# A change to a kernel

A Trainium2 kernel in raw Bass. Each change is traced through the code before it is run; then its result is given, and at the end why.

## The inputs

From the reference program:

~~~python
D_MODEL = 2048
BATCH = 1
SEQ = 512
DEPTH = 1
DEC_BATCH = 8
DEC_SEQ = 4
PAST_LEN = 4096
PAGE_SIZE = 128
D_RNN = D_MODEL // 2
RNN_HEADS = 8
RNN_HEAD_DIM = D_RNN // RNN_HEADS
RNN_CONV_W = 4
LRU_C = 8.0
D_CONV = D_MODEL // 2
CONV_W = 31
N_KEYS = 128
N_EXPERTS = N_KEYS * N_KEYS
PEER_HEADS = 8
PEER_TOPK = 16
D_KEY = 256
D_HALF = D_KEY // 2
PEER_BLOCK = 128
EPS = 1e-6
IN_COLS = 2 * D_RNN + 2 * D_CONV + 2 * D_MODEL
kernel_name = 'hawk_conformer_peer_hybrid_step'
_drawn_inputs = setup_inputs
def setup_inputs(seed: int = 0) -> dict:
    key = jax.random.key(seed)
    ks = jax.random.split(key, 32)
    nrm = jax.random.normal
    f32 = jnp.float32
    u_lam = jax.random.uniform(ks[10], (DEPTH, D_RNN), f32, 0.9, 0.999)
    sig_lam = u_lam ** (1.0 / LRU_C)
    lam = jnp.log(sig_lam) - jnp.log1p(-sig_lam)
    return {
        'x_prompt': nrm(ks[0], (BATCH, SEQ, D_MODEL), f32),
        'x_sample': nrm(ks[1], (DEC_BATCH, DEC_SEQ, D_MODEL), f32),
        'state_rnn_conv': nrm(ks[2], (DEPTH, DEC_BATCH, RNN_CONV_W - 1, D_RNN), f32),
        'state_rnn_h': 0.5 * nrm(ks[3], (DEPTH, DEC_BATCH, D_RNN), f32),
        'state_cm_conv': 0.5 * nrm(ks[4], (DEPTH, DEC_BATCH, CONV_W - 1, D_CONV), f32),
        'g_mix': 1.0 + 0.02 * nrm(ks[5], (DEPTH, D_MODEL), f32),
        'w_in': nrm(ks[6], (DEPTH, D_MODEL, IN_COLS), f32) * D_MODEL ** -0.5,
        'w_rconv': nrm(ks[7], (DEPTH, RNN_CONV_W, D_RNN), f32) * RNN_CONV_W ** -0.5,
        'b_rconv': 0.01 * nrm(ks[8], (DEPTH, D_RNN), f32),
        'w_r': nrm(ks[9], (DEPTH, RNN_HEADS, RNN_HEAD_DIM, RNN_HEAD_DIM), f32) * RNN_HEAD_DIM ** -0.5,
        'b_r': 0.01 * nrm(ks[11], (DEPTH, D_RNN), f32),
        'w_i': nrm(ks[12], (DEPTH, RNN_HEADS, RNN_HEAD_DIM, RNN_HEAD_DIM), f32) * RNN_HEAD_DIM ** -0.5,
        'b_i': 0.01 * nrm(ks[13], (DEPTH, D_RNN), f32),
        'lam': lam,
        'w_a': nrm(ks[14], (DEPTH, D_RNN, D_MODEL), f32) * D_RNN ** -0.5,
        'w_cconv': nrm(ks[15], (DEPTH, CONV_W, D_CONV), f32) * CONV_W ** -0.5,
        'b_cconv': 0.01 * nrm(ks[16], (DEPTH, D_CONV), f32),
        'ln_g': 1.0 + 0.02 * nrm(ks[17], (DEPTH, D_CONV), f32),
        'ln_b': 0.01 * nrm(ks[18], (DEPTH, D_CONV), f32),
        'w_b': nrm(ks[19], (DEPTH, D_CONV, D_MODEL), f32) * D_CONV ** -0.5,
        'w_out': nrm(ks[20], (DEPTH, D_MODEL, D_MODEL), f32) * D_MODEL ** -0.5,
        'g_ffn': 1.0 + 0.02 * nrm(ks[21], (DEPTH, D_MODEL), f32),
        'w_q': nrm(ks[22], (DEPTH, D_MODEL, PEER_HEADS * D_KEY), f32) * D_MODEL ** -0.5,
        'keys1': nrm(ks[23], (DEPTH, PEER_HEADS, N_KEYS, D_HALF), f32) * D_HALF ** -0.5,
        'keys2': nrm(ks[24], (DEPTH, PEER_HEADS, N_KEYS, D_HALF), f32) * D_HALF ** -0.5,
        'u_tab': nrm(ks[25], (DEPTH, N_EXPERTS, D_MODEL), f32) * D_MODEL ** -0.5,
        'v_tab': 0.25 * nrm(ks[26], (DEPTH, N_EXPERTS, D_MODEL), f32),
        'g_final': 1.0 + 0.02 * nrm(ks[27], (D_MODEL,), f32),
    }
def setup_inputs(seed=0):
    import zlib
    import numpy as np
    out = dict(_drawn_inputs(seed))
    spreads = {}
    factors = {'b_r': 21.518,
     'b_i': 8.0,
     'b_cconv': 4.781,
     'ln_g': 4.267,
     'ln_b': 7.125,
     'g_ffn': 3.164,
     'g_final': 7.938}
    for name, (base, spread) in spreads.items():
        noise = np.random.default_rng([zlib.crc32(name.encode()), seed]).standard_normal(out[name].shape)
        drawn = base * np.exp(spread * noise) if base else spread * noise
        out[name] = __import__('jax').numpy.asarray(drawn.astype(out[name].dtype))
    for name, factor in factors.items():
        out[name] = (out[name] * factor).astype(out[name].dtype)
    return out
~~~

## The kernel

This version passes the check below. Parts that the changes do not touch are left out, as marked.

~~~python
import concourse.bass as bass
from concourse import mybir
from contextlib import ExitStack
F32 = mybir.dt.float32
F32R = mybir.dt.float32r
I32 = mybir.dt.int32
U32 = mybir.dt.uint32
ALU = mybir.AluOpType
ACT = mybir.ActivationFunctionType
AX = mybir.AxisListType
P = 128
D = 2048
DC = D // P
CH = 1024
CC = CH // P
TP = 512
NB, NS = 8, 4
TS = NB * NS
T = TP + TS
TH = T // 2
TX = TP + P
NT = TX // P
RW, CW = 4, 31
RPAD = RW - 1 + NS
CPAD = CW - 1 + NS
RFLAT = RW - 1 + TP + NB * RPAD
CFLAT = CW - 1 + TP + NB * CPAD
SCAN = TP + NB * (NS + 1)
# ... lines 29 to 37 left out
NA, NBT = P + TS, 3 * P
COLS = (slice(NBT, T), slice(0, NBT))
WIDTH = (NA, NBT)
TILES = (slice(0, 2), slice(2, 5))
# ... lines 42 to 54 left out
PER_CHUNK = 20 + CW + 4
# ... lines 56 to 58 left out
PIECE = KP * P
R_WR, R_BR, R_BRG, R_BIG, R_LAM = 0, 4, 5, 6, 7
R_WC, R_BC, R_LNG, R_LNB, R_GM = 8, 39, 40, 41, 42
R_SRC, R_SH, R_N = 44, 68, 76
# ... lines 63 to 70 left out
class Steps:
    def __init__(self, eng, sem):
        self.eng, self.sem, self.base, self.n = eng, sem, 0, 0
    def mark(self, ins):
        ins.then_inc(self.sem, 1)
        self.n += 1
    def link(self, ins, alone=False):
        self.mark(ins)
# ... lines 79 to 81 left out
    def before(self, back):
        self.eng.wait_ge(self.sem, self.base + self.n + 1 - back)
# ... lines 84 to 91 left out
def hybrid_step(nc, x_prompt, x_sample, state_rnn_conv, state_rnn_h, state_cm_conv, g_mix, w_in,
# ... lines 93 to 106 left out
    with ExitStack() as ctx:
# ... lines 108 to 113 left out
        def region(at, n, dt=F32):
            regions.append(nc.alloc_sbuf_tensor_at(f"region{len(regions)}", [P, n], dt, offset=ARENA_AT + 4 * at))
            return regions[-1][:, :]
        o_w = 2 * DC * T
        o_2 = o_w + 8 * PIECE
        o_3 = o_2 + NT * D
# ... lines 120 to 123 left out
        xh = region(0, DC * T, F32R).rearrange("p (k t) -> p k t", t=T)
        xl = region(DC * T, DC * T, F32R).rearrange("p (k t) -> p k t", t=T)
        xh_f, xl_f = xh.bitcast(F32), xl.bitcast(F32)
        wlo_t = region(o_w, 4 * PIECE, F32R)
        whi_t = region(o_w + 4 * PIECE, 4 * PIECE, F32R)
        wlo = [wlo_t[:, s * PIECE:(s + 1) * PIECE] for s in range(4)]
        whi = [whi_t[:, s * PIECE:(s + 1) * PIECE] for s in range(4)]
        wraw = [region(o_w + s * PIECE, PIECE) for s in range(4)]
        wide = [wraw[s].rearrange("p (k n) -> p k n", n=2 * P) for s in range(4)]
        whi_f = [whi[s].bitcast(F32) for s in range(4)]
        junk = region(0, D)
        xp = region(DC * T, DC * T).rearrange("p (k t) -> p k t", t=T)
        reg_d = region(o_2, NT * D)
        reg_c = region(o_3, NT * D)
        xt = reg_c.rearrange("p (t d) -> p t d", d=D)
        o_h = o_2 + 9896
        reg_h = region(o_h, 2 * CC * T + CC * E_N)
        ha = reg_h[:, 0:CC * T].rearrange("p (c t) -> p c t", t=T)
        dc = reg_h[:, CC * T:2 * CC * T].rearrange("p (c t) -> p c t", t=T)
        ex = reg_h[:, 2 * CC * T:2 * CC * T + CC * E_N].rearrange("p (c e) -> p c e", e=E_N)
        o_u = o_h + CC * T
        o_b = o_2 + 3072
        xa = region(0, 2 * D).rearrange("p (t d) -> p t d", d=D)
        xna = region(2 * D, 2 * D).rearrange("p (t d) -> p t d", d=D)
# ... lines 148 to 154 stand in the diff
        xnb = region(o_b, 3 * D).rearrange("p (t d) -> p t d", d=D)
        junk_n = [region(3 * D, D), region(o_h, D)]
        u_a = [region(at, D) for at in (o_w + 4 * PIECE, o_w + 6 * PIECE, o_u)]
        v_a = [region(at, D) for at in (o_u + D, o_u + 2 * D)]
        u_b = [region(at, D) for at in (o_w + 4 * PIECE, o_w + 6 * PIECE, o_u, 2 * D)]
        v_b = [region(at, D) for at in (o_u + D, o_u + 2 * D, 3 * D, o_2)]
        xfb = [region(at, D) for at in (o_w, o_w + 2 * PIECE, o_h)]
        xf = [xa[:, 0, :], xa[:, 1, :], xfb[0], xfb[1], xfb[2]]
        gffn = [region(o_u + 2 * D, D), region(o_2, D)]
        gfin = region(o_h + D, D)
        assert o_h + 2 * D <= o_u and o_u + 3 * D <= o_k and o_b + 3 * D <= o_h
        def xn_tile(u):
            return xna[:, u >> 3, :] if u < UNITS_A else xnb[:, (u - UNITS_A) >> 3, :]
        def xnt(g, k):
            return xnta[:, k, :] if g == 0 else xntb[k // CC][:, k % CC, :]
        def scores(u):
# ... lines 171 to 173 left out
            return xp[:, 2 * h:2 * h + 2, t * P:(t + 1) * P]
        reg_k = region(o_k, 2048)
        reg_f = region(o_f, 2 * TX)
        reg_g = region(o_g, 1216)
        keysT = reg_k.rearrange("p (s h k) -> p s h k", s=2, h=HEADS)
        diag = reg_k.rearrange("p (k m) -> p k m", m=P)
        rows = reg_d[:, 0:CH]
        cmrows = reg_d[:, CH:3 * CH].rearrange("p (a n) -> p a n", a=2)
        krows = reg_d[:, 3 * CH:5 * CH].rearrange("p (s h d) -> p s h d", s=2, h=HEADS)
        at = [0]
        def cut(n):
            at[0] += n
            return reg_d[:, at[0] - n:at[0]]
        yg, ig = cut(T), cut(T)
        xcv, bb, hh, acc31, sums = cut(576), cut(SCAN), cut(SCAN), cut(TP), cut(TS)
        rg, th, t1, t2, cg = (cut(T) for _ in range(5))
        assert 3072 <= at[0] - 5 * T and at[0] == 6032
        xrpad, glupad, aa = cut(576), cut(816), cut(SCAN)
        cmT = cut(CC * NB * (CW - 1)).rearrange("p (c e) -> p c e", c=CC)
        assert at[0] <= o_h - o_2
        spare_gate = region(o_b + 3 * D, NBT)
        assert o_b + 3 * D + NBT <= o_h
        sg = [(reg_f[:, 0:NBT], reg_f[:, NBT:2 * NBT]), (reg_f[:, 2 * NBT:3 * NBT], spare_gate)]
        blockT = [reg_f[:, j * NBT:(j + 1) * NBT] for j in range(2)]
        atm = [0]
        reg_m = region(o_m, ARENA - o_m)
# ... lines 200 to 209 left out
        par = par_t.rearrange("p (c r) -> p c r", r=R_N)
# ... lines 211 to 252 left out
        xp_ready, xb_again = sem("xp_ready"), sem("xb_again")
# ... lines 254 to 260 left out
        cg_ready, glu_ready, dc_ready = sem("cg_ready"), sem("glu_ready"), sem("dc_ready")
# ... lines 262 to 301 left out
        def _(sp):
            for t in range(NT - 1):
                sp.dma_start(xt[:, t, :], x_prompt[0, t * P:(t + 1) * P, :]).then_inc(x_in[t], 16)
            for g in range(4):
                sp.dma_start(xt[g * TS:(g + 1) * TS, NT - 1, :], xs_rows).then_inc(x_in[NT - 1], 16)
            for r, src in [(R_WR, w_rconv[0]), (R_BR, b_rconv), (R_BRG, b_r), (R_BIG, b_i), (R_LAM, lam),
                           (R_WC, w_cconv[0]), (R_BC, b_cconv), (R_LNG, ln_g), (R_LNB, ln_b),
                           (R_GM, g_mix.rearrange("l (a n) -> (l a) n", n=CH)),
                           (R_SRC, state_rnn_conv.rearrange("l b j n -> (l b j) n")), (R_SH, state_rnn_h[0])]:
                sp.dma_start(rows[r:r + src.shape[0], :], src).then_inc(rows_in, 16)
            def piece(s, w, half, col, free):
                sp.wait_ge(*free)
                part(sp)
                cols = bass.ds(col, P) if not isinstance(col, int) else slice(col, col + P)
# ... lines 316 to 330 left out
            def columns(w, col, ks, frees, s0=0):
                for n, free in enumerate(frees):
                    sp.wait_ge(*free)
                    part(sp)
                    cols = bass.ds(col, 2 * P) if not isinstance(col, int) else slice(col, col + 2 * P)
# ... lines 336 to 366 left out
            def rows_of_b():
                sp.wait_ge(gb_done, 2 * DC + 1)
                for t in range(3):
                    sp.dma_start(xp[:, :, t * P:(t + 1) * P],
# ... lines 371 to 390 left out
            for n, (dst, t) in enumerate(((y_prompt[0, 3 * P:4 * P, :], 0), (xs_out, 1), (y_prompt[0, 0:P, :], 2),
                                          (y_prompt[0, P:2 * P, :], 3), (y_prompt[0, 2 * P:3 * P, :], 4))):
                sp.wait_ge(y_ready, n + 1)
                sp.dma_start(dst, xf[t][0:TS, :] if t == 1 else xf[t]).then_inc(out_p, 16)
            sp.wait_ge(out_p, 16 * NT)
        @block.gpsimd
        def _(pool):
            step = Steps(pool, pool_step)
            step.link(nc.gpsimd.memset(ones, 1.0))
            step.link(nc.gpsimd.memset(small[:, 64:65], EPS))
            step.link(nc.gpsimd.memset(mask, 0.0))
            step.link(nc.gpsimd.memset(sel_t, 0.0))
            step.link(nc.gpsimd.affine_select(out=ident, in_=ident, compare_op=ALU.not_equal, fill=1.0,
                                              base=0, pattern=[[-1, P]], channel_multiplier=1))
            for g in range(4):
                q = slice(g * TS, (g + 1) * TS)
                step.link(nc.gpsimd.memset(mask[q, g:g + 1], 1.0))
                step.link(nc.gpsimd.tensor_copy(sel[q, 1, 0:TS], ident[q, q]))
            step.link(nc.gpsimd.iota(iota_s, pattern=[[1, TOPK]], base=0, channel_multiplier=0,
                                     allow_small_or_imprecise_dtypes=True))
            step.link(nc.gpsimd.memset(xrpad[:, 0:RW - 1], 0.0))
            step.link(nc.gpsimd.memset(glupad[:, 0:CW - 1], 0.0))
            nc.gpsimd.memset(aa, 0.0).then_inc(const_ready, 1)
            cm = state_cm_conv.rearrange("l (a b) j n -> a (l b j) n", a=2)
            for a in range(2):
                pool.dma_start(cmrows[0:NB * (CW - 1) // 2, a, :], cm[a]).then_inc(cm_in, 16)
            pool.dma_start(krows[:, 0], keys1.rearrange("l h k d -> k (l h) d")).then_inc(keys_in, 16)
            pool.dma_start(krows[:, 1], keys2.rearrange("l h k d -> k (l h) d")).then_inc(keys_in, 16)
            def gather(rows_ap, slot, landed, idx, k):
                part(pool)
                pool.indirect_dma_start(out=slot, out_offset=None, in_=rows_ap,
                                        in_offset=bass.IndirectOffsetOnAxis(ap=idx[:, k:k + 1], axis=0)
# ... lines 423 to 429 left out
            pool.wait_ge(xp_ready, 5)
            pool.dma_start(xa[:, 0, :], x_prompt[0, NBT:TP, :]).then_inc(x_again, 16)
            for g in range(4):
                pool.dma_start(xa[g * TS:(g + 1) * TS, 1, :], xs_rows).then_inc(x_again, 16)
# ... lines 434 to 474 left out
        def _(act):
# ... lines 476 to 484 left out
            def root(n, tiles=slice(0, NT)):
# ... lines 486 to 493 left out
            for b in range(2):
                last = nc.scalar.activation(par[:, 4 * b:4 * b + 4, :],
# ... lines 496 to 499 left out
            for k in range(DC):
                act.wait_ge(xT_done, k + 1)
                nc.scalar.activation(xh[:, k, :], ps[:, k % 4, 0:T], ACT.Copy,
                                     scale=par[:, k % CC, R_GM + k // CC:R_GM + k // CC + 1]).then_inc(xT_act, 1)
# ... lines 504 to 520 left out
            aa_s = aa[:, TP:SCAN].rearrange("p (b j) -> p b j", j=NS + 1)
            def one(ap, c):
                return ap[:, c:c + 1] if isinstance(c, int) else ap[:, bass.ds(c, 1)]
            def channel_chunk(c, more):
# ... lines 525 to 529 left out
                nc.scalar.activation(xr_s[:, :, RW - 1:RPAD],
                                     halves[0][:, 1, TP - TH:TH].rearrange("p (b s) -> p b s", s=NS), ACT.Copy)
                nc.scalar.activation(xr_s[:, :, 0:RW - 1],
                                     par[:, c, R_SRC:R_SH].rearrange("p (b j) -> p b j", j=RW - 1),
# ... lines 534 to 540 left out
                nc.scalar.activation(rg, ps[:, 0, 0:T], ACT.Sigmoid, bias=par[:, c, R_BRG:R_BRG + 1]).then_inc(rg_ready, 1)
                act.wait_ge(igate_done, c + 2)
                nc.scalar.activation(ig, ps[:, 1, 0:T], ACT.Sigmoid, bias=par[:, c, R_BIG:R_BIG + 1]).then_inc(ig_ready, 1)
# ... lines 544 to 547 left out
                nc.scalar.activation(aa_s[:, :, 1:NS + 1], rg[:, TP:T].rearrange("p (b s) -> p b s", s=NS),
# ... lines 549 to 568 left out
            def norm_squares(g):
                for c in range(CC):
# ... lines 571 to 573 left out
                    nc.scalar.activation(sqb[c % 2][:, COLS[g]], dc[:, c, COLS[g]], ACT.Square).then_inc(sq_ready, 1)
            def norm_root(g):
                act.wait_ge(sq_used, g * CC + CC)
                nc.scalar.activation(rg[:, COLS[g]], bank(3)[:, 0:WIDTH[g]], ACT.Sqrt, bias=eps,
                                     scale=1.0 / CH).then_inc(sd_ready, 1)
            def norm_silu(g):
                for c in range(CC):
                    act.wait_ge(scaled, g * CC + c + 1)
                    nc.scalar.activation(silu[g][:, c, :], dc[:, c, COLS[g]], ACT.Silu, scale=par[:, c, R_LNG:R_LNG + 1],
                                         bias=par[:, c, R_LNB:R_LNB + 1]).then_inc(silu_ready, 1)
# ... lines 584 to 593 left out
            act.dma_start(cc_s[0, :, 0:CW - 1 - NS, :], state_cm_conv[0, :, NS:CW - 1, :]).then_inc(out_a, 16)
# ... lines 595 to 600 left out
            for b in range(NB):
                act.dma_start(cc_s[0, b, CW - 1 - NS:CW - 1, :],
                              rows_out[E_CCS + b * NS:E_CCS + (b + 1) * NS, :]).then_inc(out_a, 16)
# ... lines 604 to 615 left out
            def widen(g, j, src):
                if g == 0:
                    nc.scalar.activation(blockT[j][:, 0:P], src[:, 0:P], ACT.Copy)
                    return nc.scalar.activation(
                        blockT[j][:, P:2 * P].rearrange("p (g t) -> p g t", g=4),
                        src[:, P:NA].unsqueeze(1).to_broadcast([P, 4, TS]), ACT.Copy)
                return nc.scalar.activation(blockT[j], src[:, 0:NBT], ACT.Copy)
# ... lines 623 to 626 left out
            def square_rows(g):
                for j in range(2):
                    act.wait_ge(x1_ready[j], CC * (g + 1) + 1)
                if g == 1:
                    act.dma_start(x1_d.rearrange("p (k t) -> p k t", t=NBT), xp[:, :, 0:NBT]).then_inc(x1_out, 16)
                for t in range(TILES[g].start, TILES[g].stop):
# ... lines 633 to 635 left out
                    else:
                        nc.scalar.activation(junk_n[1].rearrange("p (k n) -> p k n", n=P), xp[:, :, (t - 2) * P:(t - 1) * P],
# ... lines 638 to 640 left out
            def channels_out(g):
                for k in range(0, DC, 2):
                    act.wait_ge(xT_done, DC * (g + 1) + k + 1)
                    nc.scalar.activation(xnt(g, k), bank(4 + k % 4)[:, 0:WIDTH[g]], ACT.Copy).then_inc(xT_act, 1)
            def head(g, h):
# ... lines 646 to 649 left out
                for j in range(2):
                    act.wait_ge(s_done[j], HEADS * g + h + 2)
                    if g == 0:
                        nc.scalar.activation(xp[:, 2 * h + j, NBT:TP], bank(2 + j)[:, 0:P], ACT.Copy).then_inc(s_read[j], 1)
                    else:
                        nc.scalar.activation(xp[:, 2 * h + j, 0:NBT], bank(2 + j)[:, 0:NBT], ACT.Copy).then_inc(s_read[j], 1)
# ... lines 656 to 673 left out
            def expert_steps(first, end):
                for p in range(first, end):
# ... lines 676 to 691 left out
            channels_out(0)
            act.wait_ge(out_a, 16 * (6 + NB))
# ... lines 694 to 700 left out
            for i in range(PAIRS):
                first, end = steps_branch(i)
                expert_steps(first, first + 4)
                gates(1, i)
                expert_steps(first + 4, end)
# ... lines 706 to 709 left out
            channels_out(1)
# ... lines 711 to 715 left out
            def final_squares(t):
                act.wait_ge(ssq_ready, 2 * NT + t)
                nc.scalar.activation(xp[:, :, 0:P], xf[t].rearrange("p (k n) -> p k n", n=P), ACT.Square,
                                     accum_out=ssq[:, t:t + 1]).then_inc(ssq_ready, 1)
            for u in range(UNITS_B):
# ... lines 721 to 724 left out
                if u == TIDY:
# ... lines 726 to 729 left out
                    root(4, slice(0, NT - 1))
# ... lines 731 to 733 left out
            root(5, slice(NT - 1, NT))
        @block.vector
        def _(dve):
# ... lines 737 to 740 left out
            step = Steps(dve, dve_step)
            mark, link = step.mark, step.link
            stt, tt, ts_ = nc.vector.scalar_tensor_tensor, nc.vector.tensor_tensor, nc.vector.tensor_scalar
            dve.wait_ge(rms_sqrt, 1)
            link(nc.vector.reciprocal(rstd, rstd))
            for t in range(NT):
                ts_(xt[:, t, :], xt[:, t, :], rstd[:, t:t + 1], None, ALU.mult).then_inc(xn_ready, 1)
            for k in range(DC):
                dve.wait_ge(xT_act, k + 1)
                stt(out=xl[:, k, :], in0=ps[:, k % 4, 0:T],
                    scalar=par[:, k % CC, R_GM + k // CC:R_GM + k // CC + 1], in1=xh_f[:, k, :],
                    op0=ALU.mult, op1=ALU.subtract).then_inc(xT_dve, 1)
            dve.wait_ge(staged_read, 1)
            lam_c = par[:, :, R_LAM]
            stt(out=sp_a, in0=lam_c, scalar=-1.0, in1=lam_c, op0=ALU.mult, op1=ALU.max).then_inc(lam_abs, 1)
            dve.wait_ge(exp_lam, 1)
            link(ts_(sp_c, sp_b, 2.0, None, ALU.add))
            link(nc.vector.reciprocal(sp_c, sp_c))
            link(tt(sp_b, sp_b, sp_c, ALU.mult))
            link(tt(sp_c, sp_b, sp_b, ALU.mult))
            link(ts_(sp_d, sp_c, 1.0 / 17, None, ALU.mult))
            for n in (15, 13, 11, 9, 7, 5, 3):
                link(stt(out=sp_d, in0=sp_d, scalar=1.0 / n, in1=sp_c, op0=ALU.add, op1=ALU.mult))
            link(stt(out=sp_d, in0=sp_d, scalar=1.0, in1=sp_b, op0=ALU.add, op1=ALU.mult))
            link(ts_(sp_a, lam_c, -1.0, 0.0, ALU.mult, ALU.max))
            link(stt(out=sp_d, in0=sp_d, scalar=2.0, in1=sp_a, op0=ALU.mult, op1=ALU.add))
            link(ts_(cpos, sp_d, LRU_C, None, ALU.mult))
            ts_(cneg, sp_d, -LRU_C, None, ALU.mult).then_inc(lru_ready, 1)
            xr_s = xrpad[:, RW - 1 + TP:RFLAT].rearrange("p (b j) -> p b j", j=RPAD)
            gl_s = glupad[:, CW - 1 + TP:CFLAT].rearrange("p (b j) -> p b j", j=CPAD)
            aa_s = aa[:, TP:SCAN].rearrange("p (b j) -> p b j", j=NS + 1)
            bb_s = bb[:, TP:SCAN].rearrange("p (b j) -> p b j", j=NS + 1)
            hh_s = hh[:, TP:SCAN].rearrange("p (b j) -> p b j", j=NS + 1)
            xc_s = xcv[:, TP + RW - 1:TP + RW - 1 + NB * RPAD].rearrange("p (b j) -> p b j", j=RPAD)[:, :, 0:NS]
            def bs(ap):
                return ap.rearrange("p (b s) -> p b s", s=NS)
# ... lines 777 to 779 left out
            def short_conv(c):
                dve.wait_ge(xr_padded, c + 1)
                mark(nc.vector.tensor_copy(ex[:, c, E_RCP:E_RCP + 3], xrpad[:, TP:TP + RW - 1]))
                mark(nc.vector.tensor_copy(ex[:, c, E_RCS:E_RCS + 24].rearrange("p (b j) -> p b j", j=3),
                                           xr_s[:, :, NS:RPAD]))
                dve.wait_ge(igate_done, c + 1)
                link(ts_(xcv[:, 0:n4], xrpad[:, 0:n4], par[:, c, R_WR:R_WR + 1], par[:, c, R_BR:R_BR + 1],
                         ALU.mult, ALU.add))
                for k in range(1, RW):
                    ins = stt(out=xcv[:, 0:n4], in0=xrpad[:, k:k + n4], scalar=par[:, c, R_WR + k:R_WR + k + 1],
                              in1=xcv[:, 0:n4], op0=ALU.mult, op1=ALU.add)
# ... lines 791 to 793 left out
            def recurrence_and_unit(c):
                dve.wait_ge(decay_ready, c + 1)
                mark(tt(t1[:, 0:TP], aa[:, 0:TP], aa[:, 0:TP], ALU.mult))
                link(tt(bs(t1[:, TP:T]), aa_s[:, :, 1:NS + 1], aa_s[:, :, 1:NS + 1], ALU.mult))
                stt(out=t1, in0=t1, scalar=1.0, in1=th, op0=ALU.add, op1=ALU.mult).then_inc(beta2_ready, 1)
                dve.wait_ge(xcv_ready, c + 2)
                dve.wait_ge(ig_ready, c + 2)
                mark(tt(bb[:, 0:TP], ig[:, 0:TP], xcv[:, 0:TP], ALU.mult))
                mark(tt(bb_s[:, :, 1:NS + 1], bs(ig[:, TP:T]), xc_s, ALU.mult))
                link(nc.vector.tensor_copy(bb_s[:, :, 0], par[:, c, R_SH:R_N]))
                dve.wait_ge(beta_ready, c + 1)
                mark(tt(bb[:, 0:TP], bb[:, 0:TP], t2[:, 0:TP], ALU.mult))
                link(tt(bb_s[:, :, 1:NS + 1], bb_s[:, :, 1:NS + 1], bs(t2[:, TP:T]), ALU.mult))
                link(nc.vector.tensor_tensor_scan(out=hh, data0=aa, data1=bb, initial=0.0, op0=ALU.mult, op1=ALU.add))
                mark(nc.vector.tensor_copy(ex[:, c, E_HP:E_HP + 1], hh[:, TP - 1:TP]))
                mark(nc.vector.tensor_copy(ex[:, c, E_HS:E_N], hh_s[:, :, NS]))
                dve.wait_ge(yg_ready, c + 1)
                mark(tt(ha[:, c, 0:TP], hh[:, 0:TP], yg[:, 0:TP], ALU.mult))
                tt(bs(ha[:, c, TP:T]), hh_s[:, :, 1:NS + 1], bs(yg[:, TP:T]), ALU.mult).then_inc(ha_ready, 1)
                dve.wait_ge(ca_done, c + 2)
                dve.wait_ge(cg_ready, c + 2)
                mark(nc.vector.tensor_copy(gl_s[:, :, 0:CW - 1], cmT[:, c, :].rearrange("p (b j) -> p b j", j=CW - 1)))
                mark(tt(glupad[:, CW - 1:CW - 1 + TH], halves[2][:, 0, :], cg[:, 0:TH], ALU.mult))
                mark(tt(glupad[:, CW - 1 + TH:CW - 1 + TP], halves[2][:, 1, 0:TP - TH], cg[:, TH:TP], ALU.mult))
                tt(gl_s[:, :, CW - 1:CPAD], bs(halves[2][:, 1, TP - TH:TH]), bs(cg[:, TP:T]), ALU.mult).then_inc(glu_ready, 1)
                dve.wait_ge(glu_ready, c + 2)
                mark(nc.vector.tensor_copy(ex[:, c, E_CCP:E_CCP + 30], glupad[:, TP:TP + CW - 1]))
                mark(nc.vector.tensor_copy(ex[:, c, E_CCS:E_CCS + TS].rearrange("p (b j) -> p b j", j=NS),
                                           gl_s[:, :, CW - 1:CPAD]))
            def low(pair, use):
                for s in PAIR[pair]:
                    dve.wait_ge(hi_ready[s], use + 1)
                    tt(wlo[s], wraw[s], whi_f[s], ALU.subtract).then_inc(lo_ready[s], 1)
            def long_conv(c, prod, other, splits=()):
                def tap(k):
                    return par[:, c, R_WC + k:R_WC + k + 1]
                windows = bass.AP(glupad.tensor, gl_s.offset, [list(gl_s.ap[0]), [CPAD, NB], [1, NS], [1, CW]])
                taps = par[:, c, R_WC:R_WC + CW].unsqueeze(1).unsqueeze(1).to_broadcast([P, NB, NS, CW])
                products = prod.rearrange("p (b s k) -> p b s k", s=NS, k=CW)
                even, odd = dc[:, c, 0:TP], other
                mark(ts_(even, glupad[:, 0:TP], tap(0), par[:, c, R_BC:R_BC + 1], ALU.mult, ALU.add))
                mark(ts_(odd, glupad[:, 1:1 + TP], tap(1), None, ALU.mult))
                mark(tt(products, windows, taps, ALU.mult))
                for k in range(2, CW):
                    run = odd if k % 2 else even
                    step.before(2)
                    mark(stt(out=run, in0=glupad[:, k:k + TP], scalar=tap(k), in1=run, op0=ALU.mult, op1=ALU.add))
                    if k == 2:
                        step.before(2)
                        mark(nc.vector.tensor_reduce(sums, products.rearrange("p b s k -> p (b s) k"), AX.X, ALU.add))
                    for at_tap, pair, use in splits:
                        if k == at_tap:
# ... lines 846 to 851 stand in the diff
                step.enter(c, PER_CHUNK)
                short_conv(c + 1)
                long_conv(c, reg_f[:, 0:TS * CW], acc31, ((3, 0, c * 2 + 3), (11, 1, c * 2 + 3), (24, 0, c * 2 + 4)))
                recurrence_and_unit(c + 1)
                low(1, c * 2 + 4)
                step.leave(CC - 2)
            short_conv(CC - 1)
            long_conv(CC - 2, reg_f[:, 0:TS * CW], acc31, ((3, 0, 2 * CC - 1), (11, 1, 2 * CC - 1)))
# ... lines 860 to 866 stand in the diff
                dve.wait_ge(mean_read, g + 1)
                for c in range(CC):
                    tt(dc[:, c, COLS[g]], dc[:, c, COLS[g]], t1[:, COLS[g]], ALU.add).then_inc(centered, 1)
            def norm_scale(g):
                dve.wait_ge(sd_ready, g + 1)
                link(nc.vector.reciprocal(cg[:, COLS[g]], rg[:, COLS[g]]))
                for c in range(CC):
                    tt(dc[:, c, COLS[g]], dc[:, c, COLS[g]], cg[:, COLS[g]], ALU.mult).then_inc(scaled, 1)
            def merge(g, m):
                n, row = WIDTH[g], DC * g + m
                ga_, gb_ = sg[row % 2][0][:, 0:n], sg[row % 2][1][:, 0:n]
                dve.wait_ge(sga_ready, row + 3)
                dve.wait_ge(ba_done, row - row % 2 + 3)
                tt(ga_, bank(4 * (row % 2) + 2)[:, 0:n], ga_, ALU.mult).then_inc(a_gated, 1)
                dve.wait_ge(sgb_ready, row + 3)
# ... lines 882 to 895 stand in the diff
            for m in range(4, DC):
                merge(0, m)
            def add_rows(g, j):
                dve.wait_ge(outX_done[j % 2], CC * g + j // 2 + 2)
                if g == 0:
                    col = xa[:, :, j * P:(j + 1) * P]
                    tt(col, col, bank(2 + j % 2)[:, 0:2 * P].rearrange("p (t n) -> p t n", n=P),
                       ALU.add).then_inc(x1_ready[j % 2], 1)
                else:
                    tt(xp[:, j, 0:NBT], xp[:, j, 0:NBT], bank(2 + j % 2)[:, 0:NBT], ALU.add).then_inc(x1_ready[j % 2], 1)
            def normalise_rows(g):
                dve.wait_ge(rms_sqrt, 2 + g)
                link(nc.vector.reciprocal(rstd[:, TILES[g]], rstd[:, TILES[g]]))
                dve.wait_ge(gffn_in, 16 * (g + 1))
                for t in range(TILES[g].start, TILES[g].stop):
                    if g == 0:
                        stt(out=xna[:, t, :], in0=xa[:, t, :], scalar=rstd[:, t:t + 1], in1=gffn[0],
                            op0=ALU.mult, op1=ALU.mult).then_inc(xn_ready, 1)
                    else:
                        b = t - 2
                        stt(out=xnb[:, b, :].rearrange("p (k n) -> p k n", n=P), in0=xp[:, :, b * P:(b + 1) * P],
                            scalar=rstd[:, t:t + 1], in1=gffn[1].rearrange("p (k n) -> p k n", n=P),
                            op0=ALU.mult, op1=ALU.mult).then_inc(xn_ready, 1)
            def channels_out(g):
                for k in range(1, DC, 2):
                    dve.wait_ge(xT_done, DC * (g + 1) + k + 1)
                    nc.vector.tensor_copy(xnt(g, k), bank(4 + k % 4)[:, 0:WIDTH[g]]).then_inc(xT_dve, 1)
            def fifth_tile(h):
                for j in range(2):
                    dve.wait_ge(s_done[j], h + 2)
                    dve.wait_ge(s4_read[j], h + 1)
                    own = sc_s[:, h % 2, j, :]
                    stt(out=own, in0=bank(6 + j)[:, 0:P], scalar=mask[:, h // 2:h // 2 + 1], in1=own,
                        op0=ALU.mult, op1=ALU.add).then_inc(s4_read[j], 1)
            def top16(vals, spare, out_v, out_i):
                part(dve)
                link(nc.vector.max(out_v[:, 0:8], vals), alone=True)
                mark(nc.vector.max_index(out_i[:, 0:8], out_v[:, 0:8], vals))
# ... lines 934 to 936 left out
            def route(u):
                dve.wait_ge(staged_scores, u + 1)
                for s in range(2):
                    top16(scur[:, s, :], swork[:, s, :], top[:, s, :], topi[:, s, :])
                mark(nc.vector.tensor_copy(topf, topi))
                link(tt(cand.rearrange("p (a b) -> p a b", a=TOPK),
                        top[:, 0, :].unsqueeze(2).to_broadcast([P, TOPK, TOPK]),
                        top[:, 1, :].unsqueeze(1).to_broadcast([P, TOPK, TOPK]), ALU.add))
                top16(cand, cwork, sv, si)
                ts_(nmax, sv[:, 0:1], -1.0, None, ALU.mult).then_inc(top_ready, 1)
                mark(ts_(ab[:, 0, :], si, 4, None, ALU.logical_shift_right))
                link(ts_(ab[:, 1, :], si, 15, None, ALU.bitwise_and))
                link(nc.vector.tensor_copy(abf, ab.rearrange("p s k -> p (s k)")))
                eq3 = eq.rearrange("p (a c) -> p a c", c=TOPK)
                eq4 = eq.rearrange("p (s a c) -> p s a c", s=2, c=TOPK)
                link(tt(eq3, abf.unsqueeze(2).to_broadcast([P, 2 * TOPK, TOPK]),
                        iota_s.unsqueeze(1).to_broadcast([P, 2 * TOPK, TOPK]), ALU.is_equal))
                link(tt(eq4, eq4, topf.unsqueeze(2).to_broadcast([P, 2, TOPK, TOPK]), ALU.mult))
                link(nc.vector.tensor_reduce(ei.rearrange("p s k -> p (s k)"), eq3, AX.X, ALU.add))
                link(stt(out=idx_u[u % 2], in0=ei[:, 0, :], scalar=float(NK), in1=ei[:, 1, :],
                         op0=ALU.mult, op1=ALU.add))
                mark(nc.vector.tensor_copy(idx_all[:, u * TOPK:(u + 1) * TOPK], idx_u[u % 2]))
                dve.wait_ge(exp_ready, u + 1)
                link(nc.vector.reciprocal(ersum, esum))
                ts_(gate[u % 2], ex16, ersum, None, ALU.mult).then_inc(routed, 1)
            def expert_weights(u):
                dve.wait_ge(gelu_ready, u + 1)
                dve.wait_ge(routed, u + 1)
                tt(w_all[:, u * TOPK:(u + 1) * TOPK], gel, gate[u % 2], ALU.mult).then_inc(w_ready, 1)
            def dot_row(p):
                u, s = p // TOPK, p % SLOTS_U
                dve.wait_ge(ua_landed[s], 16 * (p // SLOTS_U + 1))
                stt(out=u_a[s], in0=u_a[s], scalar=1.0, in1=xn_tile(u), op0=ALU.mult, op1=ALU.mult,
                    accum_out=dots[u % 2][:, p % TOPK:p % TOPK + 1]).then_inc(dot_a, 1)
            def value_row(v):
# ... lines 972 to 976 left out
                stt(out=xf[u >> 3], in0=v_a[s], scalar=w_all[:, v:v + 1], in1=xf[u >> 3],
                    op0=ALU.mult, op1=ALU.add).then_inc(v_added, 1)
            def expert_steps(first, end):
                for p in range(first, end):
                    u, k = divmod(p, TOPK)
                    if p < ROWS_A:
                        dot_row(p)
                    if k == 1 and 0 < u <= UNITS_A:
                        expert_weights(u - 1)
                    if k == 3 and u < UNITS_A:
                        route(u + 1)
                    if p >= V_LAG:
                        value_row(p - V_LAG)
            dve.wait_ge(x_again, 16 * 5)
# ... lines 991 to 1002 stand in the diff
                expert_steps(*STEPS_Q[h])
            for i in range(PAIRS):
                first, end = steps_branch(i)
                expert_steps(first, first + 4)
                if i:
                    merge(1, 2 * i - 2)
                    merge(1, 2 * i - 1)
                expert_steps(first + 4, end)
            merge(1, DC - 2)
            merge(1, DC - 1)
            dve.wait_ge(xb_again, 16 * 3)
            for j in range(DC):
# ... lines 1015 to 1017 left out
            channels_out(1)
# ... lines 1019 to 1022 left out
            nc.vector.tensor_copy(xf[1][0:TS, :], acc[1][0:TS, :]).then_inc(fold_read, 1)
            def dot(u, k):
                s = k % SLOTS
                dve.wait_ge(ub_landed[s], u * (16 * TOPK // SLOTS) + 16 * (k // SLOTS + 1))
                stt(out=u_b[s], in0=u_b[s], scalar=1.0, in1=xn_tile(UNITS_A + u), op0=ALU.mult,
                    op1=ALU.mult, accum_out=dots[u % 2][:, k:k + 1]).then_inc(dot_b, 1)
            def add_unit(v):
# ... lines 1030 to 1032 left out
                tt(tile_v, tile_v, acc[v % 2], ALU.add).then_inc(acc_read, 1)
            def normalised(tiles, n):
                dve.wait_ge(rms_sqrt, n)
                link(nc.vector.reciprocal(rstd[:, tiles], rstd[:, tiles]))
                for t in range(tiles.start, tiles.stop):
                    stt(out=xf[t], in0=xf[t], scalar=rstd[:, t:t + 1], in1=gfin,
# ... lines 1039 to 1041 left out
            for u in range(UNITS_B):
                for k in range(TOPK):
# ... lines 1044 to 1046 left out
                    if k == 3 and u < UNITS_B - 1:
                        route(UNITS_A + u + 1)
                    if k == 5 and u > LEAD:
                        add_unit(u - LEAD - 1)
                if u == TIDY + 1:
                    normalised(slice(0, NT - 1), 4)
# ... lines 1053 to 1057 left out
            for n, k in enumerate(SHARED):
# ... lines 1059 to 1062 left out
                stt(out=xfb[2], in0=v_b[s], scalar=w_all[:, e:e + 1], in1=xfb[2],
                    op0=ALU.mult, op1=ALU.add).then_inc(end_added, 1)
            dve.wait_ge(end_added, len(SHARED))
            add_unit(last)
            normalised(slice(NT - 1, NT), 5)
        @block.tensor
        def _(pe):
# ... lines 1070 to 1081 left out
            def tokens_to_channels_all():
                pe.wait_ge(xn_ready, NT)
                for k in range(DC):
# ... lines 1085 to 1090 left out
                    tr(ps[:, k % 4, TP:T], xt[0:TS, NT - 1, k * P:(k + 1) * P],
                       ident[0:TS, 0:TS]).then_inc(xT_done, 1)
                pe.wait_ge(xT_act, DC)
                pe.wait_ge(xT_dve, DC)
            def tokens_to_channels(g):
                pe.wait_ge(xn_ready, NT + TILES[g].stop)
                for k in range(DC):
                    if k >= 4:
                        pe.wait_ge(xT_dve if k % 2 else xT_act, DC + CC * g + (k - 4) // 2 + 1)
                    if g == 0:
                        tr(bank(4 + k % 4)[:, 0:P], xna[:, 0, k * P:(k + 1) * P], ident)
                        last = tr(bank(4 + k % 4)[:, P:NA], xna[0:TS, 1, k * P:(k + 1) * P], ident[0:TS, 0:TS])
# ... lines 1103 to 1123 left out
            def product3(j, pair, n, ready=None):
                for half, s in enumerate(PAIR[pair]):
                    pe.wait_ge(lo_ready[s], n + 1)
                    for q in range(KP):
# ... lines 1128 to 1130 left out
                        hi, lo = whi[s][:, q * P:(q + 1) * P], wlo[s][:, q * P:(q + 1) * P]
                        for a in range(2):
                            h = slice(a * TH, (a + 1) * TH)
                            mm(halves[j][:, a, :], hi, xh[:, k, h], start=(k == 0), stop=False)
                            mm(halves[j][:, a, :], hi, xl[:, k, h], start=False, stop=False)
                            last = mm(halves[j][:, a, :], lo, xh[:, k, h], start=False, stop=(k == DC - 1))
# ... lines 1137 to 1153 left out
            xc_s = xcv[:, TP + RW - 1:TP + RW - 1 + NB * RPAD].rearrange("p (b j) -> p b j", j=RPAD)[:, :, 0:NS]
            with pe.Fori(0, CC) as c:
# ... lines 1156 to 1164 left out
                for s, (read, done) in enumerate(((xr_padded, rgate_done), (yg_ready, igate_done))):
                    pe.wait_ge(read, c + 1)
                    mm(ps[:, s, 0:TP], gw[:, s, :], xcv[:, 0:TP], start=True, stop=True)
                    mm(ps[:, s, TP:T].rearrange("p (b s) -> p b s", s=NS), gw[:, s, :], xc_s,
# ... lines 1169 to 1171 left out
            def xp_of(g):
                return lambda k: xp[:, k, COLS[g]]
            def ha_of(g):
                return lambda k: ha[:, k, COLS[g]]
            def silu_of(g):
                return lambda k: silu[g][:, k, :]
# ... lines 1178 to 1186 left out
            def gate_b(g, i):
                pe.wait_ge(sgb_ready, i * 2 + (DC * g + 2))
                product_pair(banks(1), 0, 4, i * 3 + (USES_CC + USES_G * g + 1), g, xp_of(g), w_used).then_inc(gb_done, 2)
# ... lines 1190 to 1195 left out
            def branch_pair(g, i):
                gate_a(g, i)
                gate_b(g, i)
                branch_a(g, i)
                branch_b(g, i)
            def norm_mean(g):
                for c in range(CC):
                    last = mm(bank(3)[:, 0:WIDTH[g]], ones, dc[:, c, COLS[g]], start=(c == 0), stop=(c == CC - 1))
                last.then_inc(mean_done, 1)
            def norm_squares(g):
                sqb = (th, t2)
                for c in range(CC):
                    pe.wait_ge(sq_ready, g * CC + c + 1)
                    last = mm(bank(3)[:, 0:WIDTH[g]], ones, sqb[c % 2][:, COLS[g]], start=(c == 0), stop=(c == CC - 1))
                    last.then_inc(sq_used, 1)
            pe.wait_ge(xp_ready, 1)
# ... lines 1212 to 1214 left out
            gate_b(0, 0)
            pe.wait_ge(cg_ready, CC + 1)
            pe.wait_ge(ha_ready, CC + 1)
            pe.wait_ge(dc_ready, CC)
            for c in range(CC):
                last = tr(ps[0:E_N, 3, c * P:(c + 1) * P], ex[:, c, :], ident)
            last.then_inc(exT_done, 1)
            pe.wait_ge(ig_ready, CC + 1)
            norm_mean(0)
            pe.wait_ge(exT_read, 1)
            branch_a(0, 0)
            pe.wait_ge(mean_read, 1)
            norm_squares(0)
            pe.wait_ge(sd_ready, 1)
# ... lines 1229 to 1234 stand in the diff
            pe.wait_ge(mean_read, 2)
            branch_b(0, 1)
            gate_a(0, 2)
            pe.wait_ge(merged_ready, 6)
            norm_squares(1)
            gate_b(0, 2)
            branch_a(0, 2)
            pe.wait_ge(sd_ready, 2)
            branch_b(0, 2)
            with pe.Fori(3, PAIRS) as i:
                branch_pair(0, i)
            def back_to_tokens(g, j):
                pe.wait_ge(outT_ready[j % 2], CC * g + j // 2 + 2)
                pe.wait_ge(x1_ready[j % 2], CC * g + j // 2 + 1)
# ... lines 1249 to 1251 left out
            def score(g, h, j):
                pe.wait_ge(qT_ready[j], HEADS * g + h + 2)
                pe.wait_ge(s_read[j], HEADS * g + h + 1)
                pe.wait_ge(s4_read[j], (h if g == 0 else HEADS) + 1)
                for t in range(2 + g):
                    out = bank(6 + j)[:, 0:P] if g == 0 and t == 1 else bank(2 + j)[:, t * P:(t + 1) * P]
                    last = mm(out, blockT[j][:, t * P:(t + 1) * P], keysT[:, j, h, :], start=True, stop=True)
                last.then_inc(s_done[j], 1)
            def second_half(g):
# ... lines 1261 to 1266 left out
                    product_pair((bank(n), bank(n + 1)), 0, 4, USES_CC + USES_G * g + 3 * PAIRS + i, g,
                                 merged_of(g), out_used).then_inc(out_done, 1)
                    if i:
                        back_to_tokens(g, 2 * i - 2)
                        back_to_tokens(g, 2 * i - 1)
                back_to_tokens(g, DC - 2)
                back_to_tokens(g, DC - 1)
                tokens_to_channels(g)
                for h in range(HEADS):
                    n = 4 * (h % 2)
                    if h >= 2:
                        for j in range(2):
# ... lines 1279 to 1287 stand in the diff
                    pe.wait_ge(s4_read[j], HEADS + 1)
                    pe.wait_ge(s_read[j], HEADS * (g + 1) + 1)
                    pe.wait_ge(qT_ready[j], HEADS * (g + 1) + 1)
            second_half(0)
            pe.wait_ge(xp_ready, 5)
            with pe.Fori(0, DC // 2) as i:
                branch_pair(1, i)
            second_half(1)
            pe.wait_ge(v_added, ROWS_A)
            for b in range(4):
                last = mm(acc[1][0:TS, b * 512:(b + 1) * 512], sel[:, 1, 0:TS], xf[1][:, b * 512:(b + 1) * 512],
                          start=True, stop=True)
            last.then_inc(fold_done, 1)
# ... lines 1301 to 1319 left out
_OUTS = [(1, TP, D), (NB, NS, D), (1, 1, RW - 1, CH), (1, 1, CH), (1, 1, CW - 1, CH),
         (1, NB, RW - 1, CH), (1, NB, CH), (1, NB, CW - 1, CH)]
# ... lines 1322 to 1336 left out
~~~

## The check

Each version is built for the chip and then run in the instruction-level simulator with its race detector on. The run must end, and the outputs must be finite and agree with the reference within bounds. A version can fail by a data race, a semaphore race, a deadlock, NaN or inf, wrong values, a read of memory that it has not written, or a refusal by the build. The simulator fills memory that was never written with NaN and refuses most reads of bytes that still belong to an earlier tile.

## Change 1, to the kernel above

~~~diff
--- before.py
+++ after.py
@@ -148,7 +148,7 @@
         sc_s = region(4 * D, 2 * 2 * NK).rearrange("p (n s k) -> p n s k", s=2, k=NK)
         merged = [region(2 * D, DC * NA).rearrange("p (m t) -> p m t", t=NA),
                   region(o_b, DC * NBT).rearrange("p (m t) -> p m t", t=NBT)]
-        silu = [region(o_2 + 6032, CC * NA).rearrange("p (c t) -> p c t", t=NA),
+        silu = [region(o_2 + 7976, CC * NA).rearrange("p (c t) -> p c t", t=NA),
                 region(o_2, CC * NBT).rearrange("p (c t) -> p c t", t=NBT)]
         xnta = region(o_b, DC * NA).rearrange("p (k t) -> p k t", t=NA)
         xntb = [region(at, CC * NBT).rearrange("p (k t) -> p k t", t=NBT) for at in (o_2, o_h)]
@@ -846,6 +846,36 @@
                             low(pair, use)
                 link(ts_(dc[:, c, TP:T], sums, par[:, c, R_BC:R_BC + 1], None, ALU.add))
                 tt(even, even, odd, ALU.add).then_inc(dc_ready, 1)
+            def last_conv(first, end, lo, hi):
+                c = CC - 1
+                def tap(k):
+                    return par[:, c, R_WC + k:R_WC + k + 1]
+                even, odd = dc[:, c, lo:hi], acc31[:, lo:hi]
+                products = reg_d[:, 0:TS * CW].rearrange("p (b s k) -> p b s k", s=NS, k=CW)
+                for k in range(first, end):
+                    run = odd if k % 2 else even
+                    src = glupad[:, k + lo:k + hi]
+                    if k == 0:
+                        mark(ts_(even, src, tap(0), par[:, c, R_BC:R_BC + 1], ALU.mult, ALU.add))
+                    elif k == 1:
+                        mark(ts_(odd, src, tap(1), None, ALU.mult))
+                    else:
+                        step.before(2)
+                        mark(stt(out=run, in0=src, scalar=tap(k), in1=run, op0=ALU.mult, op1=ALU.add))
+                    if lo and k == 4:
+                        windows = bass.AP(glupad.tensor, gl_s.offset, [list(gl_s.ap[0]), [CPAD, NB], [1, NS], [1, CW]])
+                        taps = par[:, c, R_WC:R_WC + CW].unsqueeze(1).unsqueeze(1).to_broadcast([P, NB, NS, CW])
+                        step.before(1)
+                        mark(tt(products, windows, taps, ALU.mult))
+                    if lo and k == 6:
+                        step.before(2)
+                        mark(nc.vector.tensor_reduce(sums, products.rearrange("p b s k -> p (b s) k"), AX.X, ALU.add))
+                if end == CW:
+                    step.before(1)
+                    if lo:
+                        mark(ts_(dc[:, c, TP:T], sums, par[:, c, R_BC:R_BC + 1], None, ALU.add))
+                        step.before(1)
+                    tt(even, even, odd, ALU.add).then_inc(dc_ready, 1)
             short_conv(0)
             recurrence_and_unit(0)
             with dve.Fori(0, CC - 2) as c:
@@ -860,7 +890,7 @@
             recurrence_and_unit(CC - 1)
             dve.wait_ge(cb_done, CC + 1)
             tt(xp[:, :, COLS[0]], xh_f[:, :, COLS[0]], xl_f[:, :, COLS[0]], ALU.add).then_inc(xp_ready, 1)
-            long_conv(CC - 1, reg_d[:, 0:TS * CW], acc31)
+            last_conv(0, CW, NBT, TP)
             def norm_center(g):
                 dve.wait_ge(mean_done, g + 1)
                 ts_(t1[:, COLS[g]], bank(3)[:, 0:WIDTH[g]], -1.0 / CH, None, ALU.mult).then_inc(mean_read, 1)
@@ -882,14 +912,20 @@
                 dve.wait_ge(bb_done, row - row % 2 + 3)
                 link(tt(gb_, bank(4 * (row % 2) + 3)[:, 0:n], gb_, ALU.mult))
                 tt(merged[g][:, m, :], ga_, gb_, ALU.add).then_inc(merged_ready, 1)
+            def join_parts(quarters):
+                for q in quarters:
+                    k = slice(4 * q, 4 * q + 4)
+                    tt(xp[:, k, COLS[1]], xh_f[:, k, COLS[1]], xl_f[:, k, COLS[1]], ALU.add).then_inc(xp_ready, 1)
             norm_center(0)
-            for q in range(4):
-                k = slice(4 * q, 4 * q + 4)
-                tt(xp[:, k, COLS[1]], xh_f[:, k, COLS[1]], xl_f[:, k, COLS[1]], ALU.add).then_inc(xp_ready, 1)
+            last_conv(0, 12, 0, NBT)
             norm_scale(0)
+            last_conv(12, CW, 0, NBT)
             merge(0, 0)
             merge(0, 1)
+            dve.wait_ge(dc_ready, CC + 1)
+            join_parts((0, 1))
             norm_center(1)
+            join_parts((2, 3))
             merge(0, 2)
             merge(0, 3)
             norm_scale(1)
@@ -991,12 +1027,12 @@
             for j in range(DC):
                 add_rows(0, j)
             normalise_rows(0)
+            channels_out(0)
             link(nc.vector.memset(sc_s, 0.0))
+            fifth_tile(0)
+            route(0)
             link(nc.vector.memset(xa[TS:2 * TS, 1, :], 0.0))
             link(nc.vector.memset(xa[2 * TS:4 * TS, 1, :], 0.0))
-            channels_out(0)
-            fifth_tile(0)
-            route(0)
             fifth_tile(1)
             for h in range(2, HEADS):
                 fifth_tile(h)
@@ -1229,6 +1265,7 @@
             branch_b(0, 0, ready=silu_ready)
             gate_a(0, 1)
             pe.wait_ge(merged_ready, 4)
+            pe.wait_ge(dc_ready, CC + 1)
             norm_mean(1)
             gate_b(0, 1)
             branch_a(0, 1)
@@ -1279,9 +1316,9 @@
                             pe.wait_ge(qT_ready[j], HEADS * g + h)
                     product_pair((bank(n), bank(n + 1)), 0, 4, USES_CC + USES_G * g + 4 * PAIRS + h, g,
                                  xnt_of(g), q_used).then_inc(q_done, 1)
-                    if h:
-                        score(g, h - 1, 0)
-                        score(g, h - 1, 1)
+                    if h > 1 or h == g:
+                        score(g, h - 1 + (h == 0), 0)
+                        score(g, h - 1 + (h == 0), 1)
                 score(g, HEADS - 1, 0)
                 score(g, HEADS - 1, 1)
                 for j in range(2):
~~~

### Trace

1. Hunks in order.
 - `silu[0]` moves from `o_2 + 6032` to `o_2 + 7976` (8*160 = 1280 words).
 - New `last_conv(first, end, lo, hi)`: writes `dc`, `acc31`, `sums` and `reg_d[:, 0:992]`, reads `glupad`, increments `dc_ready`.
 - `long_conv(CC - 1, ...)` becomes `last_conv(0, CW, NBT, TP)`.
 - `join_parts` replaces the loop over four quarters. The two remaining convolution parts go around `norm_scale(0)`, and the joins move behind `merge(0, 0)` and `merge(0, 1)`, on either side of `norm_center(1)`.
 - The Vector memsets of `sc_s` and of `xa` rows move around `channels_out(0)`, `fifth_tile(0)` and `route(0)`.
 - TensorE gains `pe.wait_ge(dc_ready, CC + 1)` before `norm_mean(1)`.
 - The `score` calls of unit 0 move when g = 0.

2. Does the new place of `silu[0]` hit live data? The cuts of `reg_d` run: `yg` 0, `ig` 544, `xcv` 1088, `bb` 1664, `hh` 2216, `acc31` 2768, `sums` 3280, then five of 544 up to 6032, `xrpad` to 6608, `glupad` to 7424, `aa` (SCAN = 552) to 7976, `cmT` (8*240 = 1920) to 9896. The old place covered `glupad`, which must now outlive `norm_silu(0)`. The new one, 7976 to 9256, lies wholly in `cmT`. The last `cmT` read is in `recurrence_and_unit(CC - 1)`, before `norm_scale(0)`, whose `scaled` increments release `norm_silu(0)`. Clean.

3. `last_conv` first call, columns 384 to 512. k=0 and k=1 write even and odd. At k=2, `before(2)` waits for all marks but the latest, so k=0 has landed. After k=4 the products mark is inserted; k=5 then waits through k=4, and k=6 through the products. The reduce after k=6 uses `before(2)`, so the products have landed. The products lie in words 0 to 992, in `yg` and `ig`, whose Vector readers are in `recurrence_and_unit`; the ScalarE writers of that chunk are waited there by `ig_ready` and `yg_ready`. At the end `before(1)` covers the reduce, then the tail bias, then the final add.

4. Calls two and three, columns 0 to 384: k=0..11, then k=12..30. At k=12 `before(2)` comes after the linked reciprocal of `norm_scale(0)`, so everything up to k=11 has completed. `silu[1]` (words 0 to 3072) overlaps `acc31`, but `norm_silu(1)` needs `scaled` of group 1, which is later. In order.

5. `dc_ready` counts: the loop gives 6, `long_conv(CC - 2)` makes 7, the first `last_conv` 8 = CC, the third 9 = CC + 1; the middle call has end = 12 and adds none. TensorE's `pe.wait_ge(dc_ready, CC)` therefore means group 0's columns are ready and CC + 1 means group 1's. The new `last_conv` calls contain no cross-engine wait, and `norm_scale(0)` between them waits for `sd_ready` 1, which TensorE and ScalarE reach from group 0 data alone. No cycle.

6. The joins. `join_parts` reads `xh_f[:, k, COLS[1]]`, which is `region(0, DC * T)` with T = 544 and COLS[1] = 0 to 384. Is anything written there between the old place and the new? Among the calls now put ahead are `merge(0, 0)` and `merge(0, 1)`, ending in `tt(merged[g][:, m, :], ga_, gb_, ALU.add)`. `merged[0]` is `region(2 * D, DC * NA)`, starting at word 4096, rows of 160: m=0 is 4096 to 4256, m=1 is 4256 to 4416.
 `xh` row k starts at 544k: k=7 at 3808, k=8 at 4352. The columns joined for k=7 are 3808 to 4192, for k=8 4352 to 4736.
 So m=0 overlaps k=7 in words 4096 to 4192 (tokens 288 to 383), and m=1 overlaps k=8 in words 4352 to 4416 (tokens 0 to 63).
 In the old order all four joins were issued before `merge(0, 0)`, so those words had been read by then. Now they hold merged values when read.

7. Is the reading late on every schedule? One Vector queue runs merge(0,0), merge(0,1), the wait, `join_parts((0, 1))` (k 0 to 7), `norm_center(1)`, `join_parts((2, 3))` (k 8 to 15). The skill's VectorE page warns that a same-engine read after write is not safe without a semaphore, so a race is worth testing. For k=7: the write of merge(0,0) is followed, inside merge(0,1), by the linked `gb_` product; `link` has its waiting lines left out, but the lines around it use it as mark and wait. For k=8: `norm_center(1)` waits for `mean_done` 2, which TensorE gives only after `pe.wait_ge(merged_ready, 4)`. With TensorE's other thresholds offset by two, 4 is both first merges, so that write is ordered before the read. The read is then ordered, and of the wrong data.

8. Effect: `xp` of k=7 for 96 tokens becomes merged value plus `xl`, and likewise k=8 for 64 tokens. `xp_of(1)` feeds gates a and b of group 1 through `branch_pair(1, i)`. One block of 128 of the 2048 contraction channels is replaced per affected token, so the gate pre-activations move by a sizeable fraction, and the mixed output, the PEER routing and `y_prompt` for those tokens follow. The merged values are finite and written, so neither NaN nor an unwritten read arises here.

9. Pool's `pool.wait_ge(xp_ready, 5)` before loading `xa` (words 0 to 4096): the count is still 1 + 4, and the last join releases it, so that load does not cut in.

10. Memsets: `link(memset(sc_s))` now stands after `channels_out(0)` and still before `fifth_tile(0)`, which reads `own`. The `xa` row memsets follow `route(0)`; `xna` was computed from `xa` before, and `expert_steps`, whose `value_row` adds to `xf[1]`, comes later. Both hold.

11. Scores: for g=0, h=0 calls `score(0, 0)`, h=1 none, h=2 `score(0, 1)`, h=7 `score(0, 6)`, then 7. For g=1, h=0 none, h=1 `score(1, 0)`, h=2 `score(1, 1)`. Each head appears once. `score(0, 0)` waits for `qT_ready` 2, made from head 0's product alone, and writes banks 2, 3, 6, 7, while product 0 uses banks 0, 1 and product 1 uses 4, 5. No hang visible.

12. Weighing: the overwritten `xh` words of step 6 are certain on every schedule, and the order in step 7 keeps them from counting as a race. A strict detector objecting to the write-read pair is the only rival. Forecast: the run ends with finite but wrong prompt outputs for part of tokens 0 to 383.

Verdict before the run: it gives wrong values (chance of passing: 4 in 100).

### Result

The version read memory that it had not written, or went out of bounds.

~~~text
RuntimeError: Attempt to read data for sbuf tensor region48_97 (id: 55) accessed memory that's potentially conflicting with
  - region18_67 (line 115, 
~~~

## Trying a fix

The printed `region` calls, counted on the likely premise that no left-out line adds one before them, make region18 `silu[0]` and region48 `spare_gate`; the message is cut after line 115. Step 2 tested `silu[0]` against the cuts only. The change puts it at 7976 to 9256 from `o_2`, while `spare_gate` starts at 3072 + 6144 = 9216. `norm_silu(0)` thus overwrites 40 words of the gate that `merge(0, 1)` reads. Space is needed after `glupad` (7424) and before 9216: 7936 fits 1280 words exactly, over `cmT` and the last 40 words of `aa`, both dead after `recurrence_and_unit(CC - 1)`. The same slip is in step 6: both first merges overwrite unjoined `xh` rows 7 and 8. Quarters 0 to 2 have to be joined first; quarter 3 starts at word 6528 and can wait.

~~~diff
--- before.py
+++ after.py
@@ -149,5 +149,5 @@
         merged = [region(2 * D, DC * NA).rearrange("p (m t) -> p m t", t=NA),
                   region(o_b, DC * NBT).rearrange("p (m t) -> p m t", t=NBT)]
-        silu = [region(o_2 + 7976, CC * NA).rearrange("p (c t) -> p c t", t=NA),
+        silu = [region(o_2 + 7936, CC * NA).rearrange("p (c t) -> p c t", t=NA),
                 region(o_2, CC * NBT).rearrange("p (c t) -> p c t", t=NBT)]
         xnta = region(o_b, DC * NA).rearrange("p (k t) -> p k t", t=NA)
@@ -921,10 +921,10 @@
             norm_scale(0)
             last_conv(12, CW, 0, NBT)
+            join_parts((0, 1, 2))
             merge(0, 0)
             merge(0, 1)
             dve.wait_ge(dc_ready, CC + 1)
-            join_parts((0, 1))
             norm_center(1)
-            join_parts((2, 3))
+            join_parts((3,))
             merge(0, 2)
             merge(0, 3)
~~~

`silu[0]` now ends at 9216, where `spare_gate` begins, and starts 512 words past `glupad`. The merges before the last join write words 4096 to 4416, all in rows joined by then. `xp_ready` still rises in quarter order to 5, and no new wait enters, so no cycle appears. What remains is a left-out tensor over the new place, or an ordering fault in the split convolution or moved scores that the refused read hid. Chance of passing: 84 in 100.

The patched version passed the check.

The pass confirms that the overlap of `silu[0]` and `spare_gate` was a fault and that the patch cures it; that `norm_silu(0)` writes before `merge(0, 1)` reads rests on left-out lines. The join order was not tested alone, and the patched version was not run on a chip. Three of four joins lose their place behind the first merges. Only quarters 1 and 2 had to move ahead of the first merges: quarter 0 holds rows 0 to 3, which no merge writes, and by the printed waits on `xp_ready` it could stay later. Step 6 itself made no slip; it found this second overlap in the change.

## Why change 1 failed

The deciding rule is the stated check: most reads of bytes that still belong to an earlier tile are refused. The old place, 6032 to 7312, never met `spare_gate`, and all four joins were issued before `merge(0, 0)`.

The join order falls under the same rule: `xh_f` would read words last written through `merged[0]`. No run showed that fault alone.

A chip would be harmed too (not run). `branch_b` reads `silu[0]` for every pair while odd rows keep storing gates, so one of the two is overwritten whichever order holds.

The trace in hindsight. Step 2 is the error, in its last word, "Clean." The new place does lie wholly in `cmT`, but the step assumed that nothing but the cuts of `reg_d` occupies that arena, though `spare_gate` is declared a few lines below them.

Step 12 is also wrong about the class. Steps 6 to 8 found a real second overlap by arithmetic, but took it for wrong values. It too is a read of bytes last written under another region's name, so by the stated check it pointed to a refused read. Step 8 excluded only NaN and an unwritten read; it did not ask which region the bytes then belonged to. Those joins stand later on the Vector queue than `merge(0, 1)`, so the refusal of the gate would hide them. In the patched version quarters 0 to 2 are joined before both merges.

To carry over. When a buffer in a hand-laid arena moves, compare its new start and end with every region live at that time, separately declared aliases included, not only with the cuts of the region it sits in. When a read moves behind a write, make the same comparison for the bytes of both. Most reads of bytes overwritten through another region are refused by this simulator before wrong values can appear.
